# A change to a kernel

A Trainium2 kernel in Tile. Each change is traced through the code before it is run; then its result is given, and at the end why.

## The inputs

From the reference program:

~~~python
D_MODEL = 1024
BATCH = 1
SEQ = 1024
DEPTH = 1
DEC_BATCH = 8
DEC_SEQ = 4
PAST_LEN = 8192
PAGE_SIZE = 128
D_MIX = 2 * D_MODEL
POOL_WIDTH = D_MIX // 4
POOL_WINDOWS = (2, 4, 8, 16)
POOL_GROUPS = len(POOL_WINDOWS)
POOL_GDIM = POOL_WIDTH // POOL_GROUPS
POOL_BUF = max(POOL_WINDOWS) - 1
SSD_WIDTH = D_MIX // 2
SSD_HEAD_DIM = 64
SSD_HEADS = SSD_WIDTH // SSD_HEAD_DIM
SSD_GROUPS = 2
SSD_HPG = SSD_HEADS // SSD_GROUPS
SSD_STATE = 128
SSD_CHUNK = 128
SSD_GN = SSD_GROUPS * SSD_STATE
SSD_CONV_DIM = SSD_WIDTH + 2 * SSD_GN
CONV_WIDTH = 4
LRU_WIDTH = D_MIX // 4
LRU_HEADS = 8
LRU_HDIM = LRU_WIDTH // LRU_HEADS
LRU_C = 8.0
N_MEM = 256
MEM_HEADS = 4
MEM_HDIM = D_MODEL // MEM_HEADS
D_FF = -(-8 * D_MODEL // (3 * 256)) * 256
EPS = 1e-6
OFF_POOL = 0
OFF_Z = OFF_POOL + POOL_WIDTH
OFF_XBC = OFF_Z + SSD_WIDTH
OFF_DT = OFF_XBC + SSD_CONV_DIM
OFF_GATE = OFF_DT + SSD_HEADS
OFF_LRU = OFF_GATE + LRU_WIDTH
N_IN = OFF_LRU + LRU_WIDTH
F32 = jnp.float32
~~~

The reference program's inputs, by name, type and shape:

~~~text
x_prompt: float32 [1, 1024, 1024]
x_sample: float32 [8, 4, 1024]
mem_prompt: float32 [1, 256, 1024]
state_pool: float32 [1, 8, 15, 512]
state_ssd_conv: float32 [1, 8, 3, 1536]
state_ssd: float32 [1, 8, 16, 64, 128]
state_lru_conv: float32 [1, 8, 3, 512]
state_lru: float32 [1, 8, 512]
cache_mem_k: float32 [1, 8, 256, 4, 256]
cache_mem_v: float32 [1, 8, 256, 4, 256]
norm_mix: float32 [1, 1024]
w_in: float32 [1, 1024, 4112]
pool_w: float32 [1, 4, 128, 128]
pool_scale: float32 [1, 512]
ssd_conv_w: float32 [1, 4, 1536]
ssd_conv_b: float32 [1, 1536]
ssd_dt_bias: float32 [1, 16]
ssd_a_log: float32 [1, 16]
ssd_d: float32 [1, 16]
ssd_norm: float32 [1, 1024]
lru_conv_w: float32 [1, 4, 512]
lru_conv_b: float32 [1, 512]
lru_wa: float32 [1, 8, 64, 64]
lru_ba: float32 [1, 8, 64]
lru_wx: float32 [1, 8, 64, 64]
lru_bx: float32 [1, 8, 64]
lru_lambda: float32 [1, 512]
w_out: float32 [1, 2048, 1024]
norm_mem: float32 [1, 1024]
w_mem_q: float32 [1, 1024, 1024]
w_mem_k: float32 [1, 1024, 1024]
w_mem_v: float32 [1, 1024, 1024]
w_mem_o: float32 [1, 1024, 1024]
norm_ffn: float32 [1, 1024]
w_ffn_gate: float32 [1, 1024, 2816]
w_ffn_up: float32 [1, 1024, 2816]
w_ffn_down: float32 [1, 2816, 1024]
norm_final: float32 [1024]
~~~

## The kernel

This version passes the check below. Parts that the changes do not touch are left out, as marked.

~~~python
import heapq
import itertools
from contextlib import ExitStack
import concourse.bass as bass
import concourse.tile as tile
from concourse import mybir
from concourse._compat import with_exitstack
F32 = mybir.dt.float32
F32R = mybir.dt.float32r
AF = mybir.ActivationFunctionType
OP = mybir.AluOpType
PSUM = bass.MemoryType.PSUM
P = 128
SEQ, NB, NS = 1024, 8, 4
ST = NB * NS
T = SEQ + ST
CW = 352
NCH = 3
LASTP = SEQ - 2 * CW
DM = 1024
KD = DM // P
FF = 2816
FT = FF // P
NG, GK = 3, 3
F0 = NG * GK * 2
NB8 = ("B11", "B12", "B21", "B22", "T1", "T2", "T3", "T4")
LAST = ((0, 384), (384, 768), (768, T))
POOL_WINDOWS = (2, 4, 8, 16)
EPS = 1e-6
NCK = SEQ // P
CY = 15 + CW
TH = T // 2
HB = TH // 2
def _offsets():
    widths = dict(conv=16 * 5, pscale=4, gmix=8, gmem=8, gffn=8, gfin=8, gssd=8, dskip=8, alog=16, dtb=16,
                  lba=4, lbx=4, lam=4, lh0=32, sconv=288, lconv=96, icnt=64)
    out, at = {}, 0
    for k, w in widths.items():
        out[k] = (at, at + w)
        at += w
    return out, at
COFF, NCONST = _offsets()
MOFF = dict(tri=(0, 128), ident=(128, 256), tris=(256, 352), blk=(352, 448), bsel=(448, 456))
NMASK = 456
# ... lines 45 to 48 left out
NSMALL = _at
@with_exitstack
def hybrid_step(ctx, tc, xT, memT, consts_d, masks_d, wbd_d, poolw_d, spool_d, w_kv, w_xbc, w_dt, w_lg, w_pool, w_z, h0_d,
# ... lines 52 to 54 left out
    ctx.enter_context(tc.manual_schedule(engines={mybir.EngineType.PE, mybir.EngineType.SP}))
    cp = ctx.enter_context(tc.tile_pool(name="cp", bufs=1))
    wp = ctx.enter_context(tc.tile_pool(name="wp", bufs=2))
    sl = ctx.enter_context(tc.tile_pool(name="sl", bufs=28))
    ps_ = ExitStack()
    ps = ps_.enter_context(tc.tile_pool(name="ps", bufs=4, space=PSUM))
    dr = ctx.enter_context(tc.tile_pool(name="dr", bufs=1, space=bass.MemoryType.DRAM))
    cnt = [0]
    sm_bufs = 5
    def nm(s):
        cnt[0] += 1
        return f"{s}{cnt[0]}"
    def slot(dt=F32, name="s"):
        return sl.tile([P, T], dt, tag="slot", name=nm(name))
    now, queue = [0], []
    def spawn(gen):
        step(gen)
    def step(gen):
        n = next(gen, None)
        if n is not None:
            heapq.heappush(queue, (now[0] + n, next(order), gen))
    def tick():
        now[0] += 1
        while queue and queue[0][0] <= now[0]:
            step(heapq.heappop(queue)[2])
    def drain():
        while queue:
            tick()
    order = itertools.count()
    def mmps():
        return ps.tile([P, CW], F32, tag="mm", name=nm("mm"), bufs=3)
    def smps(shape=(P, 512), name="sm"):
        return ps.tile(list(shape), F32, tag="sm", name=nm(name), bufs=sm_bufs)
    def load_split(src, n, second):
        hi = wp.tile([P, n], F32R, tag="whi", name=nm("whi"), bufs=2, padded_shape=[P, 1024])
        lo = wp.tile([P, n], F32R, tag="wlo", name=nm("wlo"), bufs=2, padded_shape=[P, 1024])
        split_into(src, n, hi, lo, second)
        return hi, lo
    def split_into(src, n, hi, lo, second=nc.vector):
        for a in range(0, n, 512):
            b = min(a + 512, n)
            raw = wp.tile([P, b - a], F32, tag="wraw", name=nm("wraw"), bufs=3, padded_shape=[P, 512])
            nc.sync.dma_start(raw, src[:, a:b])
            nc.scalar.activation(hi[:, a:b], raw, AF.Copy)
            (second if a else nc.vector).tensor_tensor(lo[:, a:b], raw, hi[:, a:b].bitcast(F32), op=OP.subtract)
    def strips():
        lists = [(w_xbc[m], DM) for m in (8, 10, 0, 1, 2, 3, 9, 11, 4, 5, 6, 7)]
        lists += [(w_pool[g], DM) for g in range(4)]
        lists += [(w_lg[4 * j + t], DM) for t in range(4) for j in range(2)]
        lists += [(w_z[m], DM) for m in range(8)]
        mixers = len(lists)
        lists += [(w_out2[m], DM) for m in range(8)] + [(w_out1[m], DM) for m in range(8)]
        lists += [(w_q[m], DM) for m in range(8)]
        lists += [(w_o[0, m], 512) for m in range(8)]
        yield from one_ahead(lists, mixers)
    def one_ahead(lists, mixers=0):
        ahead = None
        for i, (s, n) in enumerate(lists):
            w, ahead = ahead, load_split(s, n, nc.gpsimd if i < mixers else nc.vector)
            if w is not None:
                yield w
        yield ahead
    weights = strips()
    def unit(out, w, xs, cols, kk):
        whi, wlo = w
        for k in range(kk):
            a, b = k * P, k * P + P
            xh, xl = xs[k]
            nc.tensor.matmul(out, whi[:, a:b], xh[:, cols], start=k == 0, stop=False)
            nc.tensor.matmul(out, whi[:, a:b], xl[:, cols], start=False, stop=False)
            nc.tensor.matmul(out, wlo[:, a:b], xh[:, cols], start=False, stop=k == kk - 1)
            if k == kk // 2 - 1:
                tick()
        tick()
    def ch(c):
        return slice(c * CW, (c + 1) * CW)
    cst = cp.tile([P, NCONST], F32, name="cst")
    msk = cp.tile([P, NMASK], F32, name="msk")
    ones = cp.tile([P, P], F32, name="ones")
    nc.vector.memset(ones, 1.0)
    def cc(name, i=None, n=1):
        a, b = COFF[name]
        return cst[:, a:b] if i is None else cst[:, a + i:a + i + n]
    def mk(name):
        a, b = MOFF[name]
        return msk[:, a:b]
# ... lines 141 to 143 left out
    sp = ctx.enter_context(tc.tile_pool(name="sp", bufs=2))
    def newton(r, v, q):
        nc.scalar.activation(q, v, AF.Sqrt)
        nc.vector.reciprocal(r, q)
        nc.vector.tensor_tensor(q, r, r, op=OP.mult)
        nc.vector.tensor_tensor(q, q, v, op=OP.mult)
        nc.vector.tensor_scalar(q, q, -0.5, 1.5, op0=OP.mult, op1=OP.add)
        nc.vector.tensor_tensor(r, r, q, op=OP.mult)
    ready = [True] * NCH
    def rstd(c, acc, rbc, n0=0, n1=2):
# ... lines 154 to 159 left out
        v = sp.tile([P, 3], F32, tag="nv", name=nm("nv"))
        r = sp.tile([P, 3], F32, tag="nr", name=nm("nr"))
        q = sp.tile([P, 3], F32, tag="nq", name=nm("nq"))
# ... lines 163 to 172 left out
    def scaled(c, fn):
        while not ready[c]:
            yield 1
        fn()
    def square_into(acc, src, first, tmp, eng=nc.gpsimd):
        if first:
            nc.scalar.activation(acc, src, AF.Square)
        else:
            nc.scalar.activation(tmp, src, AF.Square)
            eng.tensor_tensor(acc, acc, tmp, op=OP.add)
    def upair(hi, lo, src, gname, m, cols):
        nc.scalar.activation(hi[:, cols], src, AF.Copy, scale=cc(gname, m))
        nc.vector.scalar_tensor_tensor(lo[:, cols], src, cc(gname, m), hi[:, cols].bitcast(F32), op0=OP.mult, op1=OP.subtract)
    ya_dram = dr.tile([P, 8, T], F32, name="ya_dram")
    acs_dram = dr.tile([P, P], F32, name="acs_dram")
    h_dram = dr.tile([P, 8, T], F32, name="h_dram")
    hid_dram = dr.tile([P, FT // 2, 8, TH], F32, name="hid_dram")
    mx_ = ExitStack()
    tp = mx_.enter_context(tc.tile_pool(name="tp", bufs=2))
    sd = mx_.enter_context(tc.tile_pool(name="sd", bufs=1))
    outs = sd.tile([P, NSMALL], F32, name="outs")
    def so(name):
        a, b = SOFF[name]
        return outs[:, a:b]
    def token_rstd(acc, r, v, q):
        pv = smps(name="pv")
        for t in range(9):
            n = min(P, T - t * P)
            nc.tensor.matmul(pv[:n, t:t + 1], acc[:, t * P:t * P + n], ones[:, :1], start=True, stop=True)
        nc.gpsimd.memset(v, 1.0)
        nc.vector.tensor_scalar(v[:, :8], pv[:, :8], 1.0 / DM, EPS, op0=OP.mult, op1=OP.add)
        nc.vector.tensor_scalar(v[:ST, 8:], pv[:ST, 8:9], 1.0 / DM, EPS, op0=OP.mult, op1=OP.add)
        newton(r, v, q)
    kv_order = ExitStack()
    kv_order.enter_context(tc.manual_schedule(engines={mybir.EngineType.Activation, mybir.EngineType.DVE}))
# ... lines 208 to 210 left out
    raws = [slot(name="kvw")[:, :DM] for _ in range(6)]
    kvw = {}
    def issue(i, a=0, b=DM):
        nc.sync.dma_start(raws[i % 6][:, a:b], w_kv[i][:, a:b])
    def split(i, part=(0, DM)):
        if part[0] == 0:
            kvw[i] = slot(F32R, "kvh")[:, :DM], slot(F32R, "kvl")[:, :DM]
        b = slice(*part)
        hi, lo = (t[:, b] for t in kvw[i])
        nc.scalar.activation(hi, raws[i % 6][:, b], AF.Copy)
        nc.vector.tensor_tensor(lo, raws[i % 6][:, b], hi.bitcast(F32), op=OP.subtract)
    mem3 = memT.rearrange("(k p) m -> p k m", p=P)
    def load_mem(j, a, b):
        nc.sync.dma_start(mr[j][:, a:b], mem3[:, 4 * j + a:4 * j + b, :])
    def split_mem(j, a, b):
        for k in range(a, b, 2):
            e = min(k + 2, b)
            nc.scalar.activation(mhi[j][:, k:e], mr[j][:, k:e], AF.Copy)
            nc.vector.tensor_tensor(mlo[j][:, k:e], mr[j][:, k:e], mhi[j][:, k:e].bitcast(F32), op=OP.subtract)
# ... lines 230 to 250 left out
    def rstd_all():
        yield 0
        t9 = tp.tile([P, 27], F32, tag="cy", name="t9", bufs=5, padded_shape=[P, CY])
# ... lines 254 to 263 left out
    def norm_x(c):
        if c == 0:
            u.extend((slot(F32R, "uh"), slot(F32R, "ul")) for _ in range(KD))
        for k in range(KD):
            x, (hi, lo) = xs[k][:, ch(c)], u[k]
            nc.vector.scalar_tensor_tensor(x, x, cc("gmix", k), rb0[:, ch(c)], op0=OP.mult, op1=OP.mult)
            nc.scalar.activation(hi[:, ch(c)], x, AF.Copy)
            (nc.gpsimd if k % 2 else nc.vector).tensor_tensor(lo[:, ch(c)], x, hi[:, ch(c)].bitcast(F32), op=OP.subtract)
    def beside(i):
        if 0 <= i - 1 < KD:
            x = slot(name="x")
            nc.sync.dma_start(x, xT[(i - 1) * P:(i - 1 + 1) * P, :])
            xs.append(x)
        if i + 5 < 16:
            issue(i + 5)
        if i + 1 < 16:
            split(i + 1)
        k = i - 1 - 2
        if 0 <= k < KD:
            square_into(acc, xs[k], k == 0, slot(name="sq") if k else None, nc.vector if k > 4 else nc.gpsimd)
        if k == KD - 1 + 2:
            spawn(rstd_all())
    for m in range(8):
        beside(m)
        pk = ps.tile([P, 256], F32, tag="mm", name=nm("pk"), bufs=3)
        unit(pk, kvw[m], mpairs, slice(0, 256), KD)
        kt = tp.tile([P, 256], F32, tag="cy", name=nm("kt"), bufs=5, padded_shape=[P, CY])
        nc.scalar.activation(kt, pk, AF.Copy)
        nc.scalar.dma_start(ktT[m * P:(m + 1) * P, :], kt)
    wdt = tp.tile([P, KD * 16], F32, tag="cy", name="wdt", bufs=5, padded_shape=[P, CY])
# ... lines 294 to 297 left out
    pv = [ps.tile([P, 512], F32, tag="mm", name=nm("pvv"), bufs=3) for _ in range(3)] + [smps(name="pvv")]
# ... lines 299 to 318 left out
    for i in range(2):
        for j in range(2):
            vn = sd.tile([P, 512], F32, tag="seg", name=nm("vn"), bufs=4)
# ... lines 322 to 328 left out
    def softplus(p, x, n):
        tt = lambda tag: tp.tile([P, n], F32, tag=tag, name=nm("sp"), bufs=1, padded_shape=[P, CY])
# ... lines 331 to 345 left out
    dA = sd.tile([P, 144], F32, name="dA")
    acs = sd.tile([P, 144], F32, name="acs")
    dst = sd.tile([P, 144], F32, name="dst")
    eacs = sd.tile([P, 144], F32, name="eacs")
    cd = sd.tile([P, 256], F32, name="cd")
    dt = sd.tile([P, 144], F32, name="dt")
    m4 = sd.tile([P, 4], F32, name="m4")
    hb = sd.tile([P, 8], F32, name="hb")
    def dt_unit(c):
        p = mmps()
        for k in range(KD):
            for j in range(2):
                nc.tensor.matmul(p, dpad3[:, k, :], u[k][j][:, ch(c)], start=k + j == 0, stop=k + j == KD)
        nc.scalar.activation(dtT[:48, ch(c)], p[:48], AF.Copy)
        if c == NCH - 1:
            spawn(time_steps())
    def time_steps():
        dts = tp.tile([48, 96], F32, tag="cy", name="dts", bufs=5, padded_shape=[P, CY])
# ... lines 364 to 369 left out
        dtx = tp.tile([P, 144], F32, tag="cy", name="dtx", bufs=5, padded_shape=[P, CY])
# ... lines 371 to 377 left out
        aneg = sd.tile([P, 16], F32, name="aneg")
# ... lines 379 to 382 left out
        dAb = tp.tile([ST, NB, 16], F32, tag="cy", name="dAb", bufs=5, padded_shape=[P, 23, 16])
# ... lines 384 to 386 left out
        spl = sd.tile([P, 4], F32, name="spl")
# ... lines 388 to 411 left out
        at = tp.tile([P, P], F32, tag="cy", name="acsT", bufs=5, padded_shape=[P, CY])
# ... lines 413 to 417 left out
    def conv_unit(c, psum, conv_i, sstate, pout, sout, prev, y):
        raw = tp.tile([P, 3 + CW], F32, tag="raw", name=nm("raw"), bufs=3)
# ... lines 420 to 429 left out
        if c == 2:
            rs = tp.tile([P, NB, 7], F32, tag="rs", name=nm("rs"), bufs=2)
# ... lines 432 to 439 left out
    def xbc_proj(tiles):
        for m in tiles:
# ... lines 442 to 444 left out
            for c in range(NCH):
# ... lines 446 to 449 left out
                y = tp.tile([P, CW], F32, tag="cy", name=nm("cy"), bufs=5, padded_shape=[P, CY])
# ... lines 451 to 456 left out
    def ssd_prompt(g):
        Bt, Ct = xbc[8 + g], xbc[10 + g]
        hs = sd.tile([P, 512], F32, tag=f"h{g}", name=nm("h"), bufs=1)
# ... lines 460 to 462 left out
        def load(c):
            segs = [sd.tile([P, 4, P], F32, tag="seg", name=nm("seg"), bufs=4) for _ in range(2)]
            for q in range(2):
                nc.sync.dma_start(segs[q], acs_dram[None, h0(c) + 4 * q:h0(c) + 4 * q + 4, :].to_broadcast([P, 4, P]))
            return segs
        def first(c, segs):
            ea = sd.tile([P, 4, P], F32, tag="ea", name=nm("ea"), bufs=1)
# ... lines 470 to 480 left out
            cbm = sd.tile([P, P], F32, tag="cbm", name=nm("cbm"), bufs=1)
            nc.vector.tensor_tensor(cbm, pcb[:, :P], tri, op=OP.mult)
            btok = sd.tile([P, P], F32, tag="btok", name=nm("btok"), bufs=1)
# ... lines 484 to 487 left out
            xdt = sd.tile([P, 512], F32, tag="xdt", name=nm("xdt"), bufs=2)
            nc.vector.tensor_tensor(r8(xdt), r8(px), bc8(dt, c), op=OP.mult)
            xdd = sd.tile([P, 512], F32, tag="xdd", name=nm("xdd"), bufs=1)
# ... lines 491 to 494 left out
        def second(c, segs, ea, xdt, xdd, btok):
            yt = sd.tile([P, 4, P], F32, tag="yt", name=nm("yt"), bufs=1)
# ... lines 497 to 528 left out
    def ssd_sample(g):
# ... lines 530 to 532 left out
        cs = sd.tile([P, ST], F32, tag="cs", name=nm("cs"), bufs=1)
        nc.scalar.activation(cs, Ct[:, tk], AF.Copy)
        rep3 = lambda t: t[:, None, tk].to_broadcast([P, 3, ST])
        ex = sd.tile([ST, 8, 64], F32, tag="hx", name=nm("ex"), bufs=1, padded_shape=[P, 8, 64])
        nc.vector.tensor_copy(ex, eacs[:ST, hsl][:, :, None].to_broadcast([ST, 8, 64]))
        r3 = [tp.tile([P, 96], F32, tag="r3", name=nm("r3"), bufs=5) for _ in range(5)]
# ... lines 539 to 546 left out
        ebc = sd.tile([P, 4, ST], F32, tag="ebc", name=nm("ebc"), bufs=1)
# ... lines 548 to 551 left out
        cbm = sd.tile([ST, ST], F32, tag="cbms", name=nm("cbms"), bufs=1)
        nc.vector.tensor_tensor(cbm, pcb[:ST, :ST], tris[:, :ST], op=OP.mult)
        b3 = sd.tile([96, P], F32R, tag="b3", name=nm("b3"), bufs=1)
# ... lines 555 to 560 left out
        xdt = sd.tile([96, 512], F32, tag=f"h{g}", name=nm("xdts"), bufs=1, padded_shape=[P, 512])
        nc.vector.tensor_tensor(r8(xdt), r8(px[:96]), bcs(dt), op=OP.mult)
        xdd = sd.tile([96, 512], F32, tag="hx", name=nm("xdds"), bufs=1, padded_shape=[P, 512])
        nc.vector.tensor_tensor(r8(xdd), r8(xdt), bcs(dst), op=OP.mult)
        x3 = sd.tile([96, 512], F32R, tag="x3", name=nm("x3"), bufs=1)
# ... lines 566 to 572 left out
        seg = sd.tile([ST, 8, ST], F32, tag="segs", name=nm("segs"), bufs=1)
# ... lines 574 to 579 left out
        ysm = sd.tile([P, 4, ST], F32, tag="ysm", name=nm("ysm"), bufs=1)
# ... lines 581 to 585 left out
        yof = sd.tile([P, 4, ST], F32, tag="yof", name=nm("yof"), bufs=1)
        tags = [f"h{g}", "hx"] + ["xdd", "yt", "ea"] * g
        ahead = len(tags) // 2
        h0s = []
        def load_state(b):
            h0s.append(sd.tile([P, 512], F32, tag=tags[b % len(tags)], name=nm("h0"), bufs=1))
            nc.sync.dma_start(h0s[-1], h0_d[b, :, g * 512:(g + 1) * 512])
        for b in range(ahead):
            load_state(b)
        for b in range(NB):
# ... lines 596 to 598 left out
            bm = sd.tile([96, P], F32R, tag="bm", name=nm("bm"), bufs=1)
# ... lines 600 to 617 left out
    def ssd():
        yield from ssd_prompt(0)
        spawn(ssd_sample(0))
        yield from ssd_prompt(1)
        yield from ssd_sample(1)
    def lru_unit(t, c, p, raw, wbd, a, s, xgs):
        xc = tp.tile([P, CW], F32, tag="cy", name=nm("xc"), bufs=5, padded_shape=[P, CY])
# ... lines 625 to 631 left out
        lt = lambda n: tp.tile([P, CW], F32, tag="l" + n, name=nm("l" + n), bufs=1, padded_shape=[P, CY])
# ... lines 633 to 640 left out
        xg = tp.tile([P, CW], F32, tag="px", name=nm("xg"), bufs=3, padded_shape=[P, CY])
# ... lines 642 to 652 left out
        tv = tp.tile([P, NB], F32, tag="tv", name=nm("tv"), bufs=2)
# ... lines 654 to 659 left out
    def gate_unit(t, c, p, s):
        gt = tp.tile([P, CW], F32, tag="cy", name=nm("gt"), bufs=5, padded_shape=[P, CY])
        nc.scalar.activation(gt, p, AF.Gelu_apprx_tanh)
        yield 4
        nc.vector.tensor_tensor(gt, s[:, ch(c)], gt, op=OP.mult)
        nc.scalar.dma_start(ya_dram[:, 4 + t, ch(c)], gt)
    def lru():
        for t in range(4):
            wbd = sd.tile([P, 2, P], F32, tag="wbd", name=nm("wbd"), bufs=2)
# ... lines 669 to 681 left out
    H = 15
    def pool_unit(g, win, c, p, raws, pw):
        n = CW if c < 2 else LASTP
        raw = tp.tile([P, H + CW], F32, tag="px", name=nm("praw"), bufs=3)
# ... lines 686 to 691 left out
        if c == 2:
            rs = tp.tile([P, NB, H + NS], F32, tag="prs", name=nm("prs"), bufs=1)
# ... lines 694 to 697 left out
        pl = tp.tile([P, CW], F32, tag="cy", name=nm("pl"), bufs=5, padded_shape=[P, CY])
        s, L, d, i, lo = raw, H + n, 1, 0, 0
        while d < win:
            o = tp.tile([P, H + CW], F32, tag=("li", "lh")[i], name=nm("pws"), bufs=1)
# ... lines 702 to 705 left out
        if c == 0:
            e = tp.tile([P, 16], F32, tag="pe", name=nm("pe"), bufs=1)
            nc.vector.tensor_tensor(e, s[:, H:H + 16], cc("icnt", g * 16, 16), op=OP.mult)
            nc.vector.tensor_tensor(pl[:, :16], e, raw[:, H:H + 16], op=OP.subtract)
        if c == 2:
            s, d, i, lo = rs, 1, 0, 0
            while d < win:
                o = tp.tile([P, NB, H + NS], F32, tag=f"psb{i}", name=nm("psb"), bufs=1)
# ... lines 714 to 720 left out
        ya = tp.tile([P, CW], F32, tag="lr", name=nm("ya"), bufs=1, padded_shape=[P, CY])
        nc.scalar.activation(ya, pp, AF.Copy, scale=cc("pscale", g))
        nc.scalar.dma_start(ya_dram[:, g, ch(c)], ya)
    def pool():
        for g, win in enumerate(POOL_WINDOWS):
            pw = sd.tile([P, P], F32, tag="wbd", name=nm("pw"), bufs=2, padded_shape=[P, 2 * P])
            nc.sync.dma_start(pw, poolw_d[:, g])
            w = next(weights)
            raws = []
            for c in range(NCH):
                p = mmps()
                unit(p, w, u, ch(c), KD)
                spawn(pool_unit(g, win, c, p, raws, pw))
    z_pairs = []
    z_acc = []
    def z_proj(ms):
        for m in ms:
            if m == 0:
                z_acc.extend(sd.tile([P, CW], F32, tag="seg", name=nm("zacc"), bufs=4, padded_shape=[P, 512]) for _ in range(NCH))
# ... lines 740 to 742 left out
            for c in range(NCH):
                p = mmps()
                unit(p, w, u, ch(c), KD)
                zt = tp.tile([P, CW], F32, tag="cy", name=nm("zt"), bufs=5, padded_shape=[P, CY])
# ... lines 747 to 749 left out
                sq = tp.tile([P, CW], F32, tag="cy", name=nm("sq"), bufs=5, padded_shape=[P, CY]) if m else None
# ... lines 751 to 768 left out
    rp = ctx.enter_context(tc.tile_pool(name="rp", bufs=1))
    rbc = rp.tile([P, T], F32, tag="rbc", name="rbc_ssd")
    bp_ = ExitStack()
    bp = bp_.enter_context(tc.tile_pool(name="bp", bufs=1))
    h = [bp.tile([P, T], F32, tag="h", name=nm("h"), bufs=8) for _ in range(8)]
# ... lines 774 to 777 left out
    def reload():
        for i in range(8):
            t = bp.tile([P, T], F32, tag="yr", name=nm("yr"), bufs=2)
            nc.sync.dma_start(t, ya_dram[:, i, :])
            hi, lo = slot(F32R, "yh"), slot(F32R, "yl")
            nc.scalar.activation(hi, t, AF.Copy)
            nc.vector.tensor_tensor(lo, t, hi.bitcast(F32), op=OP.subtract)
            ypairs.append((hi, lo))
            yield 5
    spawn(reload())
    for m in range(8):
# ... lines 789 to 791 left out
        for c in range(NCH):
            p = mmps()
            unit(p, w, z_pairs, ch(c), 8)
            def evac(m=m, c=c, p=p):
                t = bp.tile([P, CW], F32, tag="ev", name=nm("ev"), bufs=3)
                nc.vector.tensor_tensor(t, p, rbc[:, ch(c)], op=OP.mult)
                nc.gpsimd.tensor_tensor(h[m][:, ch(c)], h[m][:, ch(c)], t, op=OP.add)
# ... lines 799 to 801 left out
    def residual(m, c, p, acc, first, gname, tmp, last=True):
        hc = h[m][:, ch(c)]
        nc.vector.tensor_tensor(hc, hc, p, op=OP.add)
        if last:
            square_into(acc, hc, first, tmp)
            if gname:
                upair(*u[m], hc, gname, m, ch(c))
    acc = rp.tile([P, T], F32, tag="acc", name="acc_mem", bufs=1)
    for m in range(8):
        w = next(weights)
        for c in range(NCH):
            p = mmps()
            unit(p, w, ypairs, ch(c), 8)
            tmp = bp.tile([P, CW], F32, tag="ev", name=nm("ev"), bufs=3)
# ... lines 816 to 818 left out
    s2 = ctx.enter_context(tc.tile_pool(name="s2", bufs=1))
    slot2 = lambda dt, name: s2.tile([P, T], dt, tag="slot2", name=nm(name), bufs=5)
    with ExitStack() as at:
        ap = at.enter_context(tc.tile_pool(name="ap", bufs=1))
        o = [None] * 8
        qq = [None] * 8
        rt = ap.tile([P, 9], F32, name="rt")
        nrt = ap.tile([P, 9], F32, name="nrt")
        def score_scale():
            yield 4
            token_rstd(acc, rt, *(ap.tile([P, 9], F32, name=t) for t in ("tv", "tq")))
            nc.vector.tensor_scalar(rt, rt, 1.0 / 16, None, op0=OP.mult)
            nc.vector.tensor_scalar(nrt, rt, -1.0, None, op0=OP.mult)
        def softmax(src, rows, out, t):
            mx = sp.tile([P, 1], F32, tag="mx", name=nm("mx"), bufs=4)
            sm = sp.tile([P, 1], F32, tag="smx", name=nm("smx"), bufs=4)
            nc.vector.tensor_reduce(mx[:rows], src, axis=mybir.AxisListType.X, op=OP.max)
            nc.vector.tensor_tensor(mx[:rows], mx[:rows], nrt[:rows, t:t + 1], op=OP.mult)
            nc.scalar.activation(out, src, AF.Exp, scale=rt[:rows, t:t + 1], bias=mx[:rows], accum_out=sm[:rows])
            nc.vector.reciprocal(sm[:rows], sm[:rows])
            nc.vector.tensor_scalar(out, out, sm[:rows], None, op0=OP.mult)
        def halves(hi, lo, src, eng=nc.vector):
            nc.scalar.activation(hi, src, AF.Copy)
            eng.tensor_tensor(lo, src, hi.bitcast(F32), op=OP.subtract)
        def q_proj(ms):
            for m in ms:
                qq[m] = (slot(F32R, "qh"), slot(F32R, "ql"))
                w = next(weights)
                for c in range(NCH):
                    p = mmps()
                    unit(p, w, u, ch(c), KD)
                    halves(qq[m][0][:, ch(c)], qq[m][1][:, ch(c)], p)
        def raw_tile(src):
            t = ap.tile([P, 2, 256], F32, tag="kvraw", name=nm("kvraw"), bufs=3)
            nc.sync.dma_start(t, src)
            return t
        def cache_pairs():
            ahead = []
            for hd in range(4):
                for src in (kc_d, vc_d):
                    for b in range(NB):
                        hi = ap.tile([P, 2, 256], F32R, tag="kvhi", name=nm("kvhi"), bufs=3)
                        lo = ap.tile([P, 2, 256], F32R, tag="kvlo", name=nm("kvlo"), bufs=3)
                        halves(hi, lo, raw_tile(src[hd, b]), nc.gpsimd if b % 2 else nc.vector)
                        ahead.append((hi, lo))
                        if len(ahead) > 2:
                            yield ahead.pop(0)
            yield from ahead
        def memory_pair(src):
            t = slot2(F32R, "mem")[:, :DM].rearrange("p (s k m) -> p s k m", s=2, k=2)
            halves(t[:, 0], t[:, 1], raw_tile(src))
            return t
        diag = rp.tile([P, T], F32R, tag="rbc", name="diag")
        nc.gpsimd.memset(diag.bitcast(F32), 0.0)
        twice = ap.tile([2 * ST, ST], F32, name="twice")
# ... lines 874 to 876 left out
        def cached(name, side):
# ... lines 878 to 890 left out
            out = ap.tile([2 * ST, 256], F32, tag="cout", name=nm("cout"), bufs=1)
            nc.scalar.activation(out, pr, AF.Copy)
            return out
        def sample_head(hd):
            def queries(k, hi, lo):
                for part, src in ((hi, qq[2 * hd + k][0]), (lo, qq[2 * hd + k][1])):
                    nc.scalar.activation(part, smp(src[:, SEQ:]).bitcast(F32), AF.Copy)
# ... lines 898 to 901 left out
            pr = ap.tile([P, 256], F32, tag="prob", name=nm("probs"), bufs=4)
# ... lines 903 to 915 left out
        def load_keys():
            a = len(kps) * 256
            kps.append(memory_pair(ktT[a:a + 256, :].rearrange("(k p) m -> p k m", p=P)))
        def head(hd):
# ... lines 920 to 926 left out
            for lt in range(13):
                if lt < 8:
# ... lines 929 to 933 left out
                    prs[lt] = ap.tile([P, 256], F32, tag="prob", name=nm("prob"), bufs=4)
                    softmax(pss, P, prs[lt], lt)
                if 2 <= lt < 10:
                    i = lt - 2
                    if i % 2 == 0:
                        pts[i // 2] = ap.tile([P, 2, 2, 256], F32R, tag="pt", name=nm("pt"), bufs=2)
# ... lines 940 to 957 left out
        def opairs(g):
            r = []
            for m in range(4 * g, 4 * g + 4):
                hi, lo = slot(F32R, "oh"), slot2(F32R, "ol") if m == 4 else slot(F32R, "ol")
                for c in range(NCH):
                    nc.scalar.activation(hi[:, ch(c)], o[m][:, ch(c)], AF.Copy)
                    nc.vector.tensor_tensor(lo[:, ch(c)], o[m][:, ch(c)], hi[:, ch(c)].bitcast(F32), op=OP.subtract)
                r.append((hi, lo))
            return r
        spawn(score_scale())
        pairs = cache_pairs()
# ... lines 969 to 978 left out
        def w_o_first(op):
            for m in range(8):
                w = next(weights)
                if m < 7:
                    nc.sync.dma_start(h[m + 1], h_dram[:, m + 1, :])
                for c in range(NCH):
                    p = mmps()
                    unit(p, w, op, ch(c), 4)
                    residual(m, c, p, None, False, None, None, last=False)
# ... lines 988 to 990 left out
        rbc = rp.tile([P, T], F32, tag="rbc", name="rbc_ffn")
    fp_ = ExitStack()
    fp = fp_.enter_context(tc.tile_pool(name="fp", bufs=1, reuse_waits="tile"))
    def both(t, c):
        return t.rearrange("p (s t) -> p s t", s=2)[:, :, c * HB:(c + 1) * HB]
    def rstd2(c):
        pv = smps(name="pv")
        cuts = [(2 * s + i, s * TH + c * HB + i * P, P) for s in range(2) for i in range(2)]
        cuts += [(4 + s, s * TH + c * HB + 2 * P, HB - 2 * P) for s in range(2)]
        for i, a, n in cuts:
            nc.tensor.matmul(pv[:n, i:i + 1], acc[:, a:a + n], ones[:, :1], start=True, stop=True)
        v, r, q = (sp.tile([P, 6], F32, tag=t, name=nm(t)) for t in ("nv", "nr", "nq"))
        nc.gpsimd.memset(v, 1.0)
        nc.vector.tensor_scalar(v[:, :4], pv[:, :4], 1.0 / DM, EPS, op0=OP.mult, op1=OP.add)
        nc.vector.tensor_scalar(v[:HB - 2 * P, 4:], pv[:HB - 2 * P, 4:6], 1.0 / DM, EPS, op0=OP.mult, op1=OP.add)
        newton(r, v, q)
        yield 2
        for s in range(2):
            pb = smps(name="pb")
            a0 = s * TH + c * HB
            for i, a, n in cuts:
                if a0 <= a < a0 + HB:
                    nc.tensor.transpose(pb[:, a - a0:a - a0 + n], r[:n, i:i + 1].to_broadcast([n, P]), ident[:n, :n])
            nc.scalar.activation(rbc[:, a0:a0 + HB], pb[:, :HB], AF.Copy)
    X, UN, T4 = {}, {}, {}
    def pair(hi, lo, src):
        nc.scalar.activation(hi, src, AF.Copy)
        nc.vector.tensor_tensor(lo, src, hi.bitcast(F32), op=OP.subtract)
    def four(t):
        return t.rearrange("p (s t) -> p s t", s=4)
    def normed(c, n0, n1):
        yield n0
        yield from rstd2(c)
        for k in range(4):
            UN[k, c] = u4 = four(slot(name="un"))
            for j in range(2):
                nc.scalar.activation(u4[:, 2 * j:2 * j + 2], both(h[k + 4 * j], c), AF.Copy, scale=cc("gffn", k + 4 * j))
                (nc.gpsimd if j else nc.vector).tensor_tensor(u4[:, 2 * j:2 * j + 2], u4[:, 2 * j:2 * j + 2], both(rbc, c),
                                                              op=OP.mult)
            for j in range(2):
                x = four(slot(F32R, "x"))
                pair(x[:, :2], x[:, 2:], u4[:, 2 * j:2 * j + 2])
                for i in range(2):
                    X[f"B{j + 1}{i + 1}", k, c] = x[:, i], x[:, 2 + i]
            if n1 and k < 3:
                yield n1
    def sums(c, n1):
        T4[c] = four(slot2(F32, "t4"))
        for k in range(4):
            u4 = UN.pop((k, c))
            tt = fp.tile([P, 4, HB], F32, tag="as", name=nm("tt"), bufs=2)
            nc.vector.tensor_tensor(tt[:, 0:2], u4[:, 1::2], u4[:, 0:2], op=OP.subtract)
            nc.vector.tensor_tensor(tt[:, 2], u4[:, 3], tt[:, 0], op=OP.subtract)
            nc.vector.tensor_tensor(T4[c][:, k], u4[:, 2], tt[:, 2], op=OP.subtract)
            x = four(slot(F32R, "x"))
            pair(x[:, :2], x[:, 2:], tt[:, 0:2])
            X["T1", k, c], X["T3", k, c] = (x[:, 0], x[:, 2]), (x[:, 1], x[:, 3])
            if k % 2 == 0:
                second = four(slot(F32R, "x"))
            hi, lo = X["T2", k, c] = second[:, k % 2 * 2], second[:, k % 2 * 2 + 1]
            pair(hi, lo, tt[:, 2])
            yield n1
    def last_sums():
        for c in range(2):
            for k in range(4):
                X["T4", k, c] = X.pop(("B12", k, c))
                pair(*X["T4", k, c], T4[c][:, k])
    held = []
    def hold():
        m = len(held)
        if m % 2 == 0:
            hold.at = [(wp if m < 4 else fp).tile([P, DM], F32R, tag=t if m < 4 else "b" + t, name=nm(t), bufs=2) for t in ("whi", "wlo")]
        hi, lo = (t[:, m % 2 * 512:m % 2 * 512 + 512] for t in hold.at)
        split_into(w_o[1, m], 512, hi, lo)
        held.append((hi, lo))
    def lefts(pairs):
        raws = []
        def load(i):
            r = [fp.tile([P, DM], F32, tag="ar", name=nm("ar"), bufs=4, padded_shape=[P, T]) for _ in range(2)]
            n = pairs[i][2]
            for k in range(2):
                for t, src in zip(r, pairs[i]):
                    nc.sync.dma_start(t[:, k * n:k * n + n], src[:, k * n:k * n + n])
            raws.append(r)
        load(0)
        for i, (_, _, z) in enumerate(pairs):
            (a11, a12), (a21, a22) = [(t[:, :z], t[:, z:2 * z]) for t in raws.pop(0)]
            if i + 1 < len(pairs):
                load(i + 1)
            if i < 2:
                for srcs in ((a11, a12), (a21, a22)):
                    yield [split_left(srcs, z)]
                continue
            sa, sb = (fp.tile([P, DM], F32, tag="as", name=nm("as"), bufs=2, padded_shape=[P, T]) for _ in range(2))
            s1, s2, s3, s4 = sa[:, :z], sa[:, z:2 * z], sb[:, :z], sb[:, z:2 * z]
            nc.gpsimd.tensor_tensor(s1, a21, a22, op=OP.add)
            nc.gpsimd.tensor_tensor(s3, a11, a21, op=OP.subtract)
            nc.vector.tensor_tensor(s2, s1, a11, op=OP.subtract)
            nc.vector.tensor_tensor(s4, a12, s2, op=OP.subtract)
            for srcs in ((a11, s2), (a12, s3), (s1, a22), (s4,)):
                hi, lo = split_left(srcs, z)
                yield [(hi[:, a:a + z], lo[:, a:a + z]) for a in range(0, len(srcs) * z, z)]
    tiles = itertools.count()
    def split_left(srcs, z):
        pool, b = (fp, "b") if next(tiles) % 2 else (wp, "")
        hi, lo = (pool.tile([P, DM], F32R, tag=b + t, name=nm(t), bufs=2) for t in ("whi", "wlo"))
        for j, src in enumerate(srcs):
            a = slice(j * z, j * z + z)
            nc.scalar.activation(hi[:, a], src, AF.Copy)
            nc.vector.tensor_tensor(lo[:, a], src, hi[:, a].bitcast(F32), op=OP.subtract)
        return hi, lo
    batches = []
    def fetch():
        x = next(gen, None)
        if x is not None:
            batches.append(x)
        return x
    def block():
        while len(batches) <= 2 and fetch():
            pass
        w = batches[0].pop(0)
        if not batches[0]:
            batches.pop(0)
        return w
    PRODUCTS = ("B11", 0, True), ("T2", 1, True), ("B21", 0, False), ("T3", 1, False), ("T1", 2, True), ("T4", 3, True), ("B22", 2, False)
    NF2 = FT // 2
    GW = 2 * GK * P
# ... lines 1118 to 1120 left out
    hold()
    for c in range(2):
        for m in range(8):
            while len(held) < min(m + 2, 8):
                hold()
            for s in range(2):
                cols = slice(s * TH + c * HB, s * TH + (c + 1) * HB)
                p = mmps()[:, :HB]
                unit(p, held[m], op1, cols, 4)
                nc.vector.tensor_tensor(h[m][:, cols], h[m][:, cols], p, op=OP.add)
            if m:
                sq = fp.tile([P, 2, HB], F32, tag="sq2", name=nm("sq"), bufs=2)
                nc.scalar.activation(sq, both(h[m], c), AF.Square)
                nc.gpsimd.tensor_tensor(both(acc, c), both(acc, c), sq, op=OP.add)
            else:
                nc.scalar.activation(both(acc, c), both(h[m], c), AF.Square)
            if c and m % 2:
                fetch()
            if c:
                nc.scalar.dma_start(h_dram[:, m, :], h[m])
        if c == 0:
            spawn(normed(0, 4, 6))
    drain()
    ps_.close()
    sm_bufs = 2
    ps_ = ExitStack()
    ps = ps_.enter_context(tc.tile_pool(name="ps2", bufs=2, space=PSUM, reuse_waits="tile"))
    DOWN = ("B11", 0, True), ("T2", 1, True), ("B21", 0, False), ("T3", 2, True), ("T1", 3, True), ("T4", 2, False), ("B22", 3, False)
    def product(i, w, G, c, kk, k0=0, table=PRODUCTS):
        xb, g, begins = table[i]
        whi, wlo = w
        for k in range(kk):
            a, b = k * P, k * P + P
            xh, xl = X[xb, k0 + k, c]
            out = G[g][:, c, :HB]
            nc.tensor.matmul(out, whi[:, a:b], xh, start=begins and k == 0, stop=False, skip_group_check=True)
            nc.tensor.matmul(out, whi[:, a:b], xl, start=False, stop=False, skip_group_check=True)
            nc.tensor.matmul(out, wlo[:, a:b], xh, start=False, stop=k == kk - 1, skip_group_check=True)
        tick()
    def strassen(kk, after, by_part=False, k0=0, table=PRODUCTS):
        G = {}
        if by_part:
            ws = [block() for _ in range(7)]
            for c in range(2):
                for i in range(7):
                    g = PRODUCTS[i][1]
                    if g not in G:
                        G[g] = ps.tile([P, 2, 512], F32, tag="st", name=nm("st"), bufs=3)
                    product(i, ws[i], G, c, kk)
                    after(i, slice(c, c + 1), G)
                G = {}
            return
        for i in range(7):
            g = table[i][1]
            if g not in G:
                G[g] = ps.tile([P, 2, 512], F32, tag="st", name=nm("st"), bufs=3)
            w = block()
            for c in range(2):
                product(i, w, G, c, kk, k0, table)
            after(i, slice(0, 2), G)
    def temps():
        t = slot2(F32, "tm")
        return [t[:, i * TH:(i + 1) * TH].rearrange("p (c t) -> p c t", c=2) for i in range(2)]
    rights = iter([(f"{PRODUCTS[i][0]}", g * GK + k) for g in range(NG) for i in range(7) for k in range(GK)])
    hids = []
    def load_right(wait):
        b, f = next(rights)
        t = slot(F32R, "xd")
        hi, lo = t[:, :TH], t[:, TH:]
        nc.sync.dma_start(lo.bitcast(F32), hid_dram[:, f, NB8.index(b)])
        hids.append(t)
        def split():
            yield wait
            nc.scalar.activation(hi, lo.bitcast(F32), AF.Copy)
            nc.vector.tensor_tensor(lo, lo.bitcast(F32), hi.bitcast(F32), op=OP.subtract)
            for c in range(2):
                X[b, 4 + f, c] = hi[:, c * HB:(c + 1) * HB], lo[:, c * HB:(c + 1) * HB]
        spawn(split())
    def load_h(m):
        h[m] = slot(name="h") if m < 3 else slot2(F32, "h")
        nc.sync.dma_start(h[m], h_dram[:, m, :])
    hid, ws = [], []
    def load_hidden():
        f = F0 + len(hid)
        hi, lo = slot(F32R, "hh"), slot(F32R, "hl")
        nc.sync.dma_start(lo.bitcast(F32), hid_dram[:, f // 2, f % 2 * 2:f % 2 * 2 + 2].rearrange("p s t -> p (s t)"))
        hid.append((hi, lo))
        yield 6
        nc.scalar.activation(hi, lo.bitcast(F32), AF.Copy)
        nc.vector.tensor_tensor(lo, lo.bitcast(F32), hi.bitcast(F32), op=OP.subtract)
    def last_strip():
        t = slot(F32R, "wd")
        m, nf = len(ws), FT - F0
        ws.append((t[:, :nf * P], t[:, nf * P:2 * nf * P]))
        raw = wp.tile([P, nf * P], F32, tag="wraw", name=nm("wraw"), bufs=3)
        nc.sync.dma_start(raw, w_down[m, :, F0 * P:])
        yield 4
        hi, lo = ws[m]
        nc.scalar.activation(hi, raw, AF.Copy)
        nc.vector.tensor_tensor(lo, raw, hi.bitcast(F32), op=OP.subtract)
    tail = [load_hidden] * 4 + [last_strip] * 8
    room = [0]
    def feed(n, wait=6):
        room[0] += n
        while len(hids) < 7 * NG * GK and room[0] >= 1:
            load_right(wait if wait else 3 + len(hids) * 3 // 4)
            room[0] -= 1
        while len(hids) == 7 * NG * GK and tail and room[0] >= (2 if tail[0] is load_hidden else 1):
            room[0] -= 2 if tail[0] is load_hidden else 1
            spawn(tail.pop(0)())
    add, sub, mul = OP.add, OP.subtract, OP.mult
    def keep(f, ga, v):
        s11, s12, s21, s22 = ga
# ... lines 1234 to 1238 left out
        else:
            parts = enumerate(ga)
        yield 2
        for n, t in parts:
            if n == 4 and f < NG * GK:
                yield 6
            nc.sync.dma_start(hid_dram[:, f, n], t.rearrange("p c t -> p (c t)"))
    def beside():
        yield from normed(1, 2, 1)
        yield 1
        yield from sums(0, 2)
        yield from sums(1, 2)
    spawn(beside())
    g2 = [slot2(F32, "tm") for _ in range(2)]
    w4 = [batches.pop(0)[0] for _ in range(4)]
    for c in range(2):
        for n in range(4):
            whi, wlo = w4[n]
            st = ps.tile([P, 2, 512], F32, tag="st", name=nm("st"), bufs=3)
            for t in range(2):
                out = st[:, t, :HB]
                for i in range(8):
                    a, b = i * P, i * P + P
# ... lines 1262 to 1277 left out
    for f in range(1, NF2):
# ... lines 1279 to 1305 left out
        def up(i, cs, G):
# ... lines 1307 to 1326 left out
            if f == NF2 - 1 and cs.start == 0 and i == 6:
                feed(12, 0)
                load_h(0)
                load_h(1)
            elif f == NF2 - 1 and cs.start == 1:
                feed({0: 2, 4: 4, 5: 3}.get(i, 0), 8)
        strassen(4, up, f == NF2 - 1)
        spawn(keep(f, ga, (v22, v12, v21, v11)))
    W = []
    for g in range(NG):
        for m in range(4):
            if g == 0 and m < 3:
                for i in (2 * m + 2, 2 * m + 3):
                    load_h(i)
            if (g, m) == (0, 0):
                feed(2)
            if g == 0:
                if m % 2 == 0:
# ... lines 1345 to 1348 left out
            def down(i, cs, G):
                at = G[DOWN[i][1]][:, cs, :HB]
                if (g, i) == (0, 0):
                    nc.scalar.activation(W[m], at, AF.Copy)
                else:
                    to = (W[m], W[m], h11, h22, h22, h21, h12)[i]
                    nc.vector.tensor_tensor(to, to, at, op=add)
                if g == NG - 1 and i == 1:
                    for x in (h22, h21, h12):
                        nc.gpsimd.tensor_tensor(x, x, W[m], op=add)
                if m == 3:
                    feed(3)
            strassen(GK, down, k0=4 + g * GK, table=DOWN)
    while tail:
        spawn(tail.pop(0)())
    drain()
    ps_.close()
    sm_bufs = 5
    ps_ = ExitStack()
    ps = ps_.enter_context(tc.tile_pool(name="ps3", bufs=4, space=PSUM, reuse_waits="tile"))
    if True:
        def finish(a, b, sq, n0, n1):
            yield n0
            n = b - a
            pv = smps(name="pv")
            v, r, q = (fp.tile([P, 4], F32, tag=t, name=nm(t), bufs=2) for t in ("fv", "fr", "fq"))
# ... lines 1375 to 1393 left out
        for a, b in LAST:
            for m in range(8):
                p = ps.tile([P, b - a], F32, tag="mm", name=nm("mm"), bufs=3)
# ... lines 1397 to 1399 left out
                sq = fp.tile([P, b - a], F32, tag="ar", name=nm("sq"), bufs=4, padded_shape=[P, T])
# ... lines 1401 to 1411 left out
_OUTS = dict(yT=(DM, T), ktT=(DM, 256), vN=(256, DM), smallo=(P, NSMALL), pssd=(P, DM), sssd=(NB, P, DM))
def _layout(i):
    import numpy as np
    c = np.ascontiguousarray
    def strips(w, kk=None):
        k, m = w.shape
        return c(w.reshape(k // P, P, m // P, P).transpose(2, 1, 0, 3).reshape(m // P, P, k))
    def feat(v):
        f = v.shape[-1]
        v = v.reshape(-1, f // P, P)
        return c(v.transpose(2, 1, 0)).reshape(P, -1)
    def rows(v):
        return np.broadcast_to(v.reshape(1, -1), (P, v.size))
# ... lines 1425 to 1444 left out
    m[:ST, 256:352] = np.tile((ss <= ls) & (ss // NS == ls // NS), 3)
    m[:ST, 352:448] = np.tile(ss // NS == ls // NS, 3)
# ... lines 1447 to 1473 left out
    at = [2 * GK * g + 2 * k + j for g in range(NG) for j in range(2) for k in range(GK)] + list(range(F0, FT))
# ... lines 1475 to 1481 left out
    def back(name, *lead):
        a, b = SOFF[name]
        n = int(np.prod(lead))
        return c(s[:, a:b].reshape(P, -1, n).transpose(2, 1, 0).reshape(1, *lead, -1))
# ... lines 1486 to 1491 left out
def kernel(**inputs):
    import numpy as np
    import concourse.bacc as bacc
    from concourse.bass_utils import run_bass_kernel_spmd
    arrays = _layout({k: np.asarray(v) for k, v in inputs.items()})
    nc = bacc.Bacc("TRN2", target_bir_lowering=False, num_devices=1, dynamic_dma_scratch_size=1024)
    args = {k: nc.dram_tensor(k, a.shape, mybir.dt.from_np(a.dtype), kind="ExternalInput").ap() for k, a in arrays.items()}
    args |= {k: nc.dram_tensor(k, s, F32, kind="ExternalOutput").ap() for k, s in _OUTS.items()}
    with tile.TileContext(nc) as tc:
        hybrid_step(tc, **args)
    r = run_bass_kernel_spmd(nc, [arrays], core_ids=[0])
    return _unlayout(r.results[0])
~~~

## The check

Each version is built for the chip and then run in the instruction-level simulator with its race detector on. The run must end, and the outputs must be finite and agree with the reference within bounds. A version can fail by a data race, a semaphore race, a deadlock, NaN or inf, wrong values, a read of memory that it has not written, or a refusal by the build. The simulator fills memory that was never written with NaN and refuses most reads of bytes that still belong to an earlier tile. Tile gives a tile its slot at its first write; tiles of one tag take their slots in the order in which the code first writes them, while other ready work may be reordered; a deadlock over slots is found when the kernel is built.

## Change 1, to the kernel above

~~~diff
--- before.py
+++ after.py
@@ -993,7 +993,7 @@
     fp = fp_.enter_context(tc.tile_pool(name="fp", bufs=1, reuse_waits="tile"))
     def both(t, c):
         return t.rearrange("p (s t) -> p s t", s=2)[:, :, c * HB:(c + 1) * HB]
-    def rstd2(c):
+    def rstd2(c, n):
         pv = smps(name="pv")
         cuts = [(2 * s + i, s * TH + c * HB + i * P, P) for s in range(2) for i in range(2)]
         cuts += [(4 + s, s * TH + c * HB + 2 * P, HB - 2 * P) for s in range(2)]
@@ -1004,7 +1004,7 @@
         nc.vector.tensor_scalar(v[:, :4], pv[:, :4], 1.0 / DM, EPS, op0=OP.mult, op1=OP.add)
         nc.vector.tensor_scalar(v[:HB - 2 * P, 4:], pv[:HB - 2 * P, 4:6], 1.0 / DM, EPS, op0=OP.mult, op1=OP.add)
         newton(r, v, q)
-        yield 2
+        yield n
         for s in range(2):
             pb = smps(name="pb")
             a0 = s * TH + c * HB
@@ -1018,22 +1018,25 @@
         nc.vector.tensor_tensor(lo, src, hi.bitcast(F32), op=OP.subtract)
     def four(t):
         return t.rearrange("p (s t) -> p s t", s=4)
-    def normed(c, n0, n1):
+    def normed(c, n0, n1, n2):
         yield n0
-        yield from rstd2(c)
-        for k in range(4):
+        yield from rstd2(c, n1)
+        def norm(k):
             UN[k, c] = u4 = four(slot(name="un"))
             for j in range(2):
                 nc.scalar.activation(u4[:, 2 * j:2 * j + 2], both(h[k + 4 * j], c), AF.Copy, scale=cc("gffn", k + 4 * j))
                 (nc.gpsimd if j else nc.vector).tensor_tensor(u4[:, 2 * j:2 * j + 2], u4[:, 2 * j:2 * j + 2], both(rbc, c),
                                                               op=OP.mult)
+        norm(0)
+        for k in range(4):
+            yield n2
+            if k < 3:
+                norm(k + 1)
             for j in range(2):
                 x = four(slot(F32R, "x"))
-                pair(x[:, :2], x[:, 2:], u4[:, 2 * j:2 * j + 2])
+                pair(x[:, :2], x[:, 2:], UN[k, c][:, 2 * j:2 * j + 2])
                 for i in range(2):
                     X[f"B{j + 1}{i + 1}", k, c] = x[:, i], x[:, 2 + i]
-            if n1 and k < 3:
-                yield n1
     def sums(c, n1):
         T4[c] = four(slot2(F32, "t4"))
         for k in range(4):
@@ -1072,23 +1075,36 @@
                 for t, src in zip(r, pairs[i]):
                     nc.sync.dma_start(t[:, k * n:k * n + n], src[:, k * n:k * n + n])
             raws.append(r)
+        def cut(i):
+            return [(t[:, :pairs[i][2]], t[:, pairs[i][2]:2 * pairs[i][2]]) for t in raws[i]]
+        def sum_tile():
+            return fp.tile([P, DM], F32, tag="as", name=nm("as"), bufs=2, padded_shape=[P, T])
+        def first_sum(i):
+            z, (_, (a21, a22)) = pairs[i][2], cut(i)
+            sa[i] = sum_tile()
+            nc.gpsimd.tensor_tensor(sa[i][:, :z], a21, a22, op=OP.add)
+        sa = {}
         load(0)
         for i, (_, _, z) in enumerate(pairs):
-            (a11, a12), (a21, a22) = [(t[:, :z], t[:, z:2 * z]) for t in raws.pop(0)]
+            (a11, a12), (a21, a22) = cut(i)
             if i + 1 < len(pairs):
                 load(i + 1)
             if i < 2:
-                for srcs in ((a11, a12), (a21, a22)):
+                for n, srcs in enumerate(((a11, a12), (a21, a22))):
                     yield [split_left(srcs, z)]
                 continue
-            sa, sb = (fp.tile([P, DM], F32, tag="as", name=nm("as"), bufs=2, padded_shape=[P, T]) for _ in range(2))
-            s1, s2, s3, s4 = sa[:, :z], sa[:, z:2 * z], sb[:, :z], sb[:, z:2 * z]
-            nc.gpsimd.tensor_tensor(s1, a21, a22, op=OP.add)
+            if i not in sa:
+                first_sum(i)
+            ta, tb = sa.pop(i), sum_tile()
+            s1, s2, s3, s4 = ta[:, :z], ta[:, z:2 * z], tb[:, :z], tb[:, z:2 * z]
             nc.gpsimd.tensor_tensor(s3, a11, a21, op=OP.subtract)
             nc.vector.tensor_tensor(s2, s1, a11, op=OP.subtract)
-            nc.vector.tensor_tensor(s4, a12, s2, op=OP.subtract)
-            for srcs in ((a11, s2), (a12, s3), (s1, a22), (s4,)):
+            for n, srcs in enumerate(((a11, s2), (a12, s3), (s1, a22), (s4,))):
                 hi, lo = split_left(srcs, z)
+                if n == 1:
+                    nc.vector.tensor_tensor(s4, a12, s2, op=OP.subtract)
+                if n == 2 and i + 1 < len(pairs):
+                    first_sum(i + 1)
                 yield [(hi[:, a:a + z], lo[:, a:a + z]) for a in range(0, len(srcs) * z, z)]
     tiles = itertools.count()
     def split_left(srcs, z):
@@ -1118,6 +1134,8 @@
     gen = lefts([(w_gu[j, 2 * f], w_gu[j, 2 * f + 1], 512) for f in range(NF2) for j in range(2)] +
                 [(w_down[2 * m, :, g * GW:(g + 1) * GW], w_down[2 * m + 1, :, g * GW:(g + 1) * GW], GK * P)
                  for g in range(NG) for m in range(4)])
+    order_ = ExitStack()
+    order_.enter_context(tc.manual_schedule(engines={mybir.EngineType.Activation, mybir.EngineType.DVE, mybir.EngineType.Pool}))
     hold()
     for c in range(2):
         for m in range(8):
@@ -1139,7 +1157,7 @@
             if c:
                 nc.scalar.dma_start(h_dram[:, m, :], h[m])
         if c == 0:
-            spawn(normed(0, 4, 6))
+            spawn(normed(0, 5, 5, 4))
     drain()
     ps_.close()
     sm_bufs = 2
@@ -1244,7 +1262,7 @@
                 yield 6
             nc.sync.dma_start(hid_dram[:, f, n], t.rearrange("p c t -> p (c t)"))
     def beside():
-        yield from normed(1, 2, 1)
+        yield from normed(1, 4, 3, 1)
         yield 1
         yield from sums(0, 2)
         yield from sums(1, 2)
@@ -1325,9 +1343,10 @@
                 vec(u2, u2, at(2), op=add)
                 vec(s12[:, cs], s12[:, cs], u2, op=mul)
             if f == NF2 - 1 and cs.start == 0 and i == 6:
-                feed(12, 0)
+                feed(7, 0)
                 load_h(0)
                 load_h(1)
+                feed(5, 0)
             elif f == NF2 - 1 and cs.start == 1:
                 feed({0: 2, 4: 4, 5: 3}.get(i, 0), 8)
         strassen(4, up, f == NF2 - 1)
@@ -1362,6 +1381,7 @@
     while tail:
         spawn(tail.pop(0)())
     drain()
+    order_.close()
     ps_.close()
     sm_bufs = 5
     ps_ = ExitStack()
~~~

### Trace

1. The diff, hunk by hunk.
 - `rstd2` takes a parameter `n`, and its `yield 2` becomes `yield n`.
 - `normed` gains `n2` and writes `un` tile k+1 before the `x` pair of tile k; both use tag `slot` (28 bufs).
 - `lefts` keeps `raws` by index, allocates tag `as` (2 bufs) through `sum_tile`, moves s4 after piece 1, and starts s1 of the next pair at piece 2.
 - `order_` opens `manual_schedule` for Activation, DVE and Pool before the first `hold()`. It closes after the down stage's `drain()`.
 - Spawns become `normed(0, 5, 5, 4)` and `normed(1, 4, 3, 1)`.
 - `feed(12, 0)` is cut into 7 and 5 around two `load_h` calls.

2. Do the `raws` indices hold? `load(0)` appends entry 0 and trip i calls `load(i + 1)`, so `cut(i)` finds entry i. `first_sum(i + 1)` runs in trip i after that load. The last trip is guarded by `i + 1 < len(pairs)`. Each load takes two of the four `ar` slots, and pair i+1's load is issued after pair i-1's last split. This closes.

3. Is s4 written before it is read? `s4 = a12 - s2` is traced at n == 1 and read by the split at n == 3; s2 is written before n == 0. s1 for i == 2 comes from the `if i not in sa` branch, and for later i from piece 2 of the trip before. Both operands are in SBUF, which is legal for GpSimd and VectorE. Names and bytes agree.

4. Do the `as` slots turn over in code order? At n == 2 the tile for `sa[i + 1]` takes the slot of `ta`, whose last read is the split of `(s1, a22)` just above it. `tb` is freed at n == 3, before the next `sum_tile()`. Alone this works. `sums` also takes `as` tiles from DVE. If a fetch leaves `lefts` in the middle of a pair while `sums` runs, `tt` needs a slot whose last reader is traced later. Whether a fetch falls there depends on the unprinted lines of the first up stage, so this stays open.

5. Does `normed` still finish in time for c = 0? The second half of the `held` loop makes 8 * 2 `unit` calls with two ticks each, 32 ticks. The waits sum to 5 + 8 + 4 * 4 = 29, because the loop over `cuts` leaves `n` at 8, and `drain()` follows. `slot` then holds op1's tiles, h[1] to h[7], 4 `un` and 8 `x`: `opairs` for the second group gives 4 hi and 3 lo because m == 4 uses `slot2`, so 26 of 28. This closes on space.

6. What does the new schedule mode change? With Activation, DVE and Pool manual, alongside PE and SP which already were, an instruction blocked on a slot holds back every later one on its engine. A tile whose first write is traced before the last read of the tile in its slot can therefore no longer be passed by other ready work. The question is whether the code up to `drain()` has such a place.

7. Weight tiles held in that part: `hold.at` is made at even m, from `wp` for m < 4 and from `fp` otherwise.
 - m = 0 and m = 2 take both `whi`/`wlo` slots of `wp`.
 - m = 4 and m = 6 take both `bwhi`/`bwlo` slots of `fp` (bufs=2).
 - `while len(held) < min(m + 2, 8)` makes all eight during c = 0, and all eight are read again by `unit(p, held[m], ...)` in c = 1.

8. Now the fetches, `if c and m % 2: fetch()`, in c = 1.
 - m = 1: `next(tiles)` is 0, so `split_left` takes `wp`. The tile of held[0] and held[1] has had its last `unit` at m = 1, traced just above. It is free.
 - m = 3: `next(tiles)` is 1, so the pool is `fp` with tags `bwhi` and `bwlo`. Both slots are full, with held[4]/held[5] and held[6]/held[7]. The earlier of these is last read by the units of m = 5 in c = 1, traced two trips later.

9. Can PE reach those units while the split waits? At m = 3 the traced order on Activation is Copy into `hi`, and on DVE `nc.vector.tensor_tensor(lo[:, a], src, ...)`. Both wait for the old `bwhi`/`bwlo` tiles to be released. The next DVE work is m = 4's `nc.vector.tensor_tensor(h[m][:, cols], h[m][:, cols], p, op=OP.add)`, and it is queued behind.

10. PSUM by hand. `mmps` has bufs=3. The adds of m = 3 precede the split on DVE, so those tiles drain. PE then runs m = 4 s = 0, m = 4 s = 1 and m = 5 s = 0, filling all three slots. m = 5 s = 1 needs the slot of m = 4 s = 0, which is freed by the DVE add behind the blocked subtract. The subtract needs `bwlo`, freed only after m = 5 s = 1 has read held[5]. The cycle is DVE subtract, PE unit m = 5 s = 1, DVE add m = 4 s = 0, DVE subtract.

11. Does anything break it? The second `bwhi` tile (held[6], held[7]) is read later still, at m = 7, so the other slot gives no exit. The version before had only PE and SP manual: DVE and Activation could take the adds of m = 4 and m = 5 ahead of the split, so the same allocation was harmless. The `normed` work uses other tags (`slot`, `sm`) and frees no `b` slot. The Trainium skill's page on the vector engine does not bear on this; the cycle is one of slots and program order.

12. The remaining place is the `feed` split. By the end of c = 0 in the last up stage the c = 0 products have had their reads traced. Twelve `xd` tiles and two `h` tiles take `slot` space as before, only in another order. `load_h(0)` and `load_h(1)` read `h_dram`, which was written in the c = 1 loop. No new fault is seen.

13. Weighing. The cycle at c = 1, m = 3 lies wholly in printed lines and holds on every schedule in which the three engines keep code order. It comes before the possible `as` conflict of step 4. The builder finds slot deadlocks, so the forecast is a deadlock reported at the build. The remaining doubt is how strictly `manual_schedule` keeps the written order.

Verdict before the run: it deadlocks (chance of passing: 8 in 100).

### Result

The version deadlocked.

~~~text
DeadlockException: Deadlock detected!
Tile fv2718_19654 (needed by I-19657, InstMemset from kernel.py::1395) is waiting for a slot of tag 'fv' of pool 'fp' (bufs=2); all of that tag's slots are held by fv2679_19316, fv2700_19497.
Tile ar1940_11601 (needed by I-11603, InstDMACopy from kernel.py::1076) is waiting for a slot of tag 'ar' of pool 'fp' (bufs=4); all of that tag's slots are held by ar1911_11412, ar1912_11417, ar1913_11418, ar1939_11600.
Tile whi1925_11508 (needed by I-11510, InstActivation from kernel.py::1115) is waiting for a slot of tag 'bwhi' of pool 'fp' (bufs=2); all of that tag's slots are held by whi1878_11156, whi1888_11228.
Tile mm1937_11583 (needed by I-11584, InstMatmult from kernel.py::123) is waiting for a slot of tag 'mm' of pool 'ps' (bufs=3); all of that tag's slots are held by mm1927_11515, mm1931_11540, mm1933_11558.
If the tiles on a line above must be live at the same time, raise bufs= for their tag or give some of them another tag.
  line 1520, in kernel: with tile.TileContext(nc) as tc:
~~~

## Trying a fix

Steps 8 to 10 found it. `whi1925` is the split fetched at m = 3; `whi1878` and `whi1888` are held[4]/held[5] and held[6]/held[7]; `mm1927`, `mm1931` and `mm1933` are the three unit outputs of step 10. The `ar` and `fv` lines follow behind.

~~~diff
--- before.py
+++ after.py
@@ -1109,5 +1109,5 @@
     tiles = itertools.count()
     def split_left(srcs, z):
-        pool, b = (fp, "b") if next(tiles) % 2 else (wp, "")
+        pool, b = (fp, "b") if next(tiles) % 4 > 1 else (wp, "")
         hi, lo = (pool.tile([P, DM], F32R, tag=b + t, name=nm(t), bufs=2) for t in ("whi", "wlo"))
         for j, src in enumerate(srcs):
~~~

Splits 0 and 1 now take the `wp` slots whose strips end at m = 1 and m = 3, splits 2 and 3 the `fp` slots that end at m = 5 and m = 7. Afterwards each slot still returns after four splits, and no space is added. The open risk is step 4: a fetch in the left-out lines of the first up stage may leave both `as` slots held while `sums` asks for `tt`. Chance of passing: 52 in 100.

The patched version deadlocked.

~~~text
DeadlockException: Deadlock detected!
Tile fv2718_19654 (needed by I-19657, InstMemset from kernel.py::1395) is waiting for a slot of tag 'fv' of pool 'fp' (bufs=2); all of that tag's slots are held by fv2679_19316, fv2700_19497.
Tile tt1994_12079 (needed by I-12080, InstTensorTensor from kernel.py::1045) is waiting for a slot of tag 'as' of pool 'fp' (bufs=2); all of that tag's slots are held by as1989_12055, as1990_12057.
Tile st2023_12317 (needed by I-12318, InstMatmult from kernel.py::1174) is waiting for a slot of tag 'st' of pool 'ps2' (bufs=3); all of that tag's slots are held by st1993_12066, st2001_12142, st2011_12220.
If the tiles on a line above must be live at the same time, raise bufs= for their tag or give some of them another tag.
  line 1520, in kernel: with tile.TileContext(nc) as tc:
~~~

### A second try, on top of the first

The first fault is gone; step 4's conflict, which it hid, now shows. `as1989` and `as1990` are the two sum tiles of a `lefts` pair, split once (likely pair i == 2). `tt1994` in `sums` needs an `as` slot, but both tiles are still to be read by splits traced later, and manual DVE queues behind it; `st2023` waits in turn. `fv` only follows. `tt` uses three of its four HB parts, so two `[P, 2, HB]` tiles of `sq2` hold it, a tag whose printed use has ended; `as` is then left to `lefts`. The same slip stands in `strassen`: with `by_part`, seven `block()` calls trace the splits of the next pair's first two pieces before any product reads the strips in those slots. They must fetch only what they pop.

~~~diff
--- before.py
+++ after.py
@@ -1042,8 +1042,8 @@
         for k in range(4):
             u4 = UN.pop((k, c))
-            tt = fp.tile([P, 4, HB], F32, tag="as", name=nm("tt"), bufs=2)
+            tt, td = (fp.tile([P, 2, HB], F32, tag="sq2", name=nm("tt"), bufs=2) for _ in range(2))
             nc.vector.tensor_tensor(tt[:, 0:2], u4[:, 1::2], u4[:, 0:2], op=OP.subtract)
-            nc.vector.tensor_tensor(tt[:, 2], u4[:, 3], tt[:, 0], op=OP.subtract)
-            nc.vector.tensor_tensor(T4[c][:, k], u4[:, 2], tt[:, 2], op=OP.subtract)
+            nc.vector.tensor_tensor(td[:, 0], u4[:, 3], tt[:, 0], op=OP.subtract)
+            nc.vector.tensor_tensor(T4[c][:, k], u4[:, 2], td[:, 0], op=OP.subtract)
             x = four(slot(F32R, "x"))
             pair(x[:, :2], x[:, 2:], tt[:, 0:2])
@@ -1052,5 +1052,5 @@
                 second = four(slot(F32R, "x"))
             hi, lo = X["T2", k, c] = second[:, k % 2 * 2], second[:, k % 2 * 2 + 1]
-            pair(hi, lo, tt[:, 2])
+            pair(hi, lo, td[:, 0])
             yield n1
     def last_sums():
@@ -1122,6 +1122,6 @@
             batches.append(x)
         return x
-    def block():
-        while len(batches) <= 2 and fetch():
+    def block(ahead=2):
+        while len(batches) <= ahead and fetch():
             pass
         w = batches[0].pop(0)
@@ -1179,5 +1179,5 @@
         G = {}
         if by_part:
-            ws = [block() for _ in range(7)]
+            ws = [block(0) for _ in range(7)]
             for c in range(2):
                 for i in range(7):
~~~

Each step of `sums` takes and finishes both `sq2` tiles before its yield, so no later-traced reader holds them, and no space is added. `block(0)` leaves the last up stage with its own four pieces, which fit the four strip slots; the down stage fetches after their last products. The risk is another slot held across code order in the left-out `up`, `keep` or `down` lines, now that three more engines keep that order. Chance of passing: 66 in 100.

The patched version passed the check.

The run confirms that no deadlock is left; it was not run on a chip. It tests neither the `block(0)` hunk nor the `sq2` hunk alone. The patch cures the slot cycles and keeps the three engines' written order, but gives up splits ahead of the down stage. "They must fetch only what they pop" is too strong: `fetch()` could resume in c = 1 after a strip's last product. The second message bears out "likely pair i == 2": `as1989` and `as1990` are numbered one after the other, and only a pair that takes the `if i not in sa` branch, which is pair 2 alone, names both sum tiles together. Where its first piece is fetched stays in left-out lines.

## Why change 1 failed

Rule: under written order, a tile's first write may not wait for a read whose own progress needs work queued behind that write on the same engine.

No printed line defines `manual_schedule`; that its order binds across a slot wait is what the first message shows. In the kernel before the change, DVE could apparently take the adds first.

The second run shows the same rule for `as`. `lefts` keeps sum tiles alive across its yields, so a user traced between two pieces of one pair (i >= 2) finds both slots taken, with the freeing splits traced later. Free order on DVE and Activation apparently let those splits pass. Under written order, a user of a tag shared with a suspended generator needs a slot that the generator does not hold, if the reads that free the held slots queue behind that user; the patch gives `sums` the tag `sq2` instead.

On a chip. The build stops while the instructions are being ordered, so no program exists and nothing reaches a chip.

The trace in hindsight. The forecast was right. Steps 8 to 10 decided the first deadlock.

Step 9's "The next DVE work is m = 4's" add is false: the delays 5, 8 (the loop over `cuts` rebinds `n`) and 4 put `normed` at tick 17, inside m = 4's first unit, and its DVE work is traced before that add.

Step 11's "uses other tags (`slot`, `sm`)" omits `nv`, `nr` and `nq`; none frees a `b` slot. Its "had only PE and SP manual" rests on the unprinted close of `kv_order`, and the adds that it lets Activation take are `nc.vector` calls, so only DVE could take them. Step 7's `while` makes seven strips, not all eight: the first comes from the `hold()` before the loop.

The first result settles step 13's doubt about strict order. The second settles step 4's open one: its `as` conflict is real. Step 12's "The remaining place is the `feed` split" passes over the `block()` calls of the last up stage, which the patched version changes too, though no run showed them at fault.

To carry over. When a change puts more engines under written order, follow every tile allocated ahead of its use, also across the yields of a generator: the last read of the tile in its slot must be traced before that first write, or need nothing that is queued behind that write on the write's engine.
